# Removal of the filler TensorE matmuls (and their waits) from the projection, differential-attention and output/FFN phases

A Trainium2 kernel in raw Bass, reviewed for correctness before it was run.

## The reference

~~~python
import math
import jax, jax.numpy as jnp
from jax import lax
import numpy as np
D_MODEL = 1024
BATCH = 1
SEQ = 2048
DEPTH = 1
DEC_BATCH = 1
DEC_SEQ = 64
PAST_LEN = 256
CHUNK = 64
N_META = 16
HEAD_DIM = 64
SWA_HEADS = 8
SWA_KV_HEADS = 2
SWA_GROUP = SWA_HEADS // SWA_KV_HEADS
WINDOW = 128
WINDOW_CHUNKS = WINDOW // CHUNK
DIFF_HEADS = 4
DIFF_V_DIM = 2 * HEAD_DIM
SWA_Q_W = SWA_HEADS * HEAD_DIM
SWA_KV_W = SWA_KV_HEADS * HEAD_DIM
DIFF_QK_W = DIFF_HEADS * 2 * HEAD_DIM
DIFF_V_W = DIFF_HEADS * DIFF_V_DIM
PROJ_W = SWA_Q_W + 2 * SWA_KV_W + 2 * DIFF_QK_W + DIFF_V_W
MIX_W = SWA_Q_W + DIFF_V_W
D_FF = -(-8 * D_MODEL // (3 * 256)) * 256
ROPE_THETA = 10000.0
NORM_EPS = 1e-6
Q_BLOCK = 128
ATTN_SCALE = HEAD_DIM ** -0.5
kernel_name = 'hymba_swa_sink_diff_attn_stream_step'
def rms_norm(x, g):
    xf = x.astype(jnp.float32)
    y = xf * lax.rsqrt(jnp.mean(xf * xf, axis=-1, keepdims=True) + NORM_EPS)
    return (y * g.astype(jnp.float32)).astype(x.dtype)
def rotate_half(x):
    x1, x2 = jnp.split(x, 2, axis=-1)
    return jnp.concatenate([-x2, x1], axis=-1)
def rope(x, pos):
    inv = ROPE_THETA ** (-jnp.arange(0, HEAD_DIM, 2, dtype=jnp.float32) / HEAD_DIM)
    ang = pos.astype(jnp.float32)[:, None] * inv[None, :]
    ang = jnp.concatenate([ang, ang], axis=-1)
    shape = (ang.shape[0],) + (1,) * (x.ndim - 3) + (HEAD_DIM,)
    cos = jnp.cos(ang).reshape(shape)
    sin = jnp.sin(ang).reshape(shape)
    xf = x.astype(jnp.float32)
    return (xf * cos + rotate_half(xf) * sin).astype(x.dtype)
def mixer_inputs(h, pos, w_in):
    b, s, _ = h.shape
    z = jnp.einsum('bsd,dp->bsp', h, w_in)
    cuts = [SWA_Q_W, SWA_Q_W + SWA_KV_W, SWA_Q_W + 2 * SWA_KV_W,
            SWA_Q_W + 2 * SWA_KV_W + DIFF_QK_W, SWA_Q_W + 2 * SWA_KV_W + 2 * DIFF_QK_W]
    qa, ka, va, qd, kd, vd = jnp.split(z, cuts, axis=-1)
    qa = rope(qa.reshape(b, s, SWA_HEADS, HEAD_DIM), pos)
    ka = rope(ka.reshape(b, s, SWA_KV_HEADS, HEAD_DIM), pos)
    va = va.reshape(b, s, SWA_KV_HEADS, HEAD_DIM)
    qd = rope(qd.reshape(b, s, DIFF_HEADS, 2, HEAD_DIM), pos)
    kd = rope(kd.reshape(b, s, DIFF_HEADS, 2, HEAD_DIM), pos)
    vd = vd.reshape(b, s, DIFF_HEADS, DIFF_V_DIM)
    return qa, ka, va, qd, kd, vd
def attn_mask(q_idx, k_idx, chunks_back):
    qi = q_idx[..., :, None]
    ki = k_idx[..., None, :]
    qc = qi // CHUNK
    kc = ki // CHUNK
    vis = (ki >= 0) & (kc <= qc)
    if chunks_back is not None:
        vis = vis & (kc > qc - chunks_back)
    meta = jnp.ones(vis.shape[:-1] + (N_META,), dtype=bool)
    return jnp.concatenate([meta, vis], axis=-1)
def sink_attention(q, k, v, mask, sinks):
    s = jnp.einsum('...qhgd,...khd->...hgqk', q, k).astype(jnp.float32) * ATTN_SCALE
    s = jnp.where(mask, s, -jnp.inf)
    sink_col = jnp.broadcast_to(sinks.astype(jnp.float32).reshape(SWA_KV_HEADS, SWA_GROUP, 1, 1),
                                s.shape[:-1] + (1,))
    p = jax.nn.softmax(jnp.concatenate([s, sink_col], axis=-1), axis=-1)[..., :-1]
    return jnp.einsum('...hgqk,...khd->...qhgd', p.astype(v.dtype), v)
def diff_attention(q, k, v, mask, lam, subln_g, lam_init):
    s = jnp.einsum('...qhcd,...khcd->...hcqk', q, k).astype(jnp.float32) * ATTN_SCALE
    s = jnp.where(mask, s, -jnp.inf)
    p = jax.nn.softmax(s, axis=-1)
    w = p[..., 0, :, :] - lam * p[..., 1, :, :]
    o = jnp.einsum('...hqk,...khe->...qhe', w.astype(v.dtype), v)
    return rms_norm(o, subln_g) * (1.0 - lam_init)
def chunk_band(x, x_meta):
    b, s = x.shape[:2]
    nc = s // CHUNK
    xc = x.reshape((b, nc, CHUNK) + x.shape[2:])
    parts = [jnp.broadcast_to(x_meta[:, None], (b, nc) + x_meta.shape[1:])]
    for w in range(WINDOW_CHUNKS - 1, -1, -1):
        pw = [(0, 0)] * xc.ndim
        pw[1] = (w, 0)
        parts.append(jnp.pad(xc, pw)[:, :nc])
    return jnp.concatenate(parts, axis=2)
def swa_prompt(qa, ka, va, ka_m, va_m, sinks):
    b, s = qa.shape[:2]
    nc = s // CHUNK
    q = qa.reshape(b, nc, CHUNK, SWA_KV_HEADS, SWA_GROUP, HEAD_DIM)
    k_band = chunk_band(ka, ka_m)
    v_band = chunk_band(va, va_m)
    c = jnp.arange(nc)
    offs = jnp.arange(WINDOW_CHUNKS - 1, -1, -1)
    j = jnp.arange(CHUNK)
    k_idx = ((c[:, None, None] - offs[None, :, None]) * CHUNK + j[None, None, :]).reshape(nc, WINDOW_CHUNKS * CHUNK)
    q_idx = jnp.arange(s).reshape(nc, CHUNK)
    mask = attn_mask(q_idx, k_idx, WINDOW_CHUNKS)[None, :, None, None]
    o = sink_attention(q, k_band, v_band, mask, sinks)
    return o.reshape(b, s, SWA_Q_W)
def diff_prompt(qd, kd_all, vd_all, lam, subln_g, lam_init):
    b, s = qd.shape[:2]
    nb = s // Q_BLOCK
    frames = jnp.arange(s)
    q_blocks = jnp.moveaxis(qd.reshape((b, nb, Q_BLOCK) + qd.shape[2:]), 1, 0)
    idx_blocks = frames.reshape(nb, Q_BLOCK)
    def block(args):
        q_blk, q_idx = args
        return diff_attention(q_blk, kd_all, vd_all, attn_mask(q_idx, frames, None), lam, subln_g, lam_init)
    o = lax.map(block, (q_blocks, idx_blocks))
    return jnp.moveaxis(o, 0, 1).reshape(b, s, DIFF_V_W)
def mix_out(a, d, w_out):
    return jnp.einsum('bsm,md->bsd', jnp.concatenate([a, d], axis=-1), w_out)
def swiglu(h, w_gate, w_up, w_down):
    g = jnp.einsum('bsd,df->bsf', h, w_gate)
    u = jnp.einsum('bsd,df->bsf', h, w_up)
    return jnp.einsum('bsf,fd->bsd', jax.nn.silu(g) * u, w_down)
def bcast(x, b):
    return jnp.broadcast_to(x, (b,) + x.shape[1:])
def setup_inputs(seed: int = 0) -> dict:
    key = jax.random.key(seed)
    ks = jax.random.split(key, 24)
    nrm = jax.random.normal
    f32 = jnp.float32
    swa_rows = min(WINDOW, PAST_LEN)
    return {
        'x_prompt': nrm(ks[0], (BATCH, SEQ, D_MODEL), f32),
        'x_sample': nrm(ks[1], (DEC_BATCH, DEC_SEQ, D_MODEL), f32),
        'cache_swa_k': nrm(ks[2], (DEPTH, DEC_BATCH, N_META + swa_rows, SWA_KV_HEADS, HEAD_DIM), f32),
        'cache_swa_v': nrm(ks[3], (DEPTH, DEC_BATCH, N_META + swa_rows, SWA_KV_HEADS, HEAD_DIM), f32),
        'cache_diff_k': nrm(ks[4], (DEPTH, DEC_BATCH, N_META + PAST_LEN, DIFF_HEADS, 2, HEAD_DIM), f32),
        'cache_diff_v': nrm(ks[5], (DEPTH, DEC_BATCH, N_META + PAST_LEN, DIFF_HEADS, DIFF_V_DIM), f32),
        'meta_tokens': nrm(ks[6], (N_META, D_MODEL), f32),
        'norm_mix_g': 1.0 + 0.02 * nrm(ks[7], (DEPTH, D_MODEL), f32),
        'w_in': nrm(ks[8], (DEPTH, D_MODEL, PROJ_W), f32) * D_MODEL ** -0.5,
        'attn_sinks': 0.5 * nrm(ks[9], (DEPTH, SWA_HEADS), f32),
        'lambda_q1': 0.1 * nrm(ks[10], (DEPTH, HEAD_DIM), f32),
        'lambda_k1': 0.1 * nrm(ks[11], (DEPTH, HEAD_DIM), f32),
        'lambda_q2': 0.1 * nrm(ks[12], (DEPTH, HEAD_DIM), f32),
        'lambda_k2': 0.1 * nrm(ks[13], (DEPTH, HEAD_DIM), f32),
        'subln_g': 1.0 + 0.02 * nrm(ks[14], (DEPTH, DIFF_V_DIM), f32),
        'w_out': nrm(ks[15], (DEPTH, MIX_W, D_MODEL), f32) * MIX_W ** -0.5,
        'norm_ffn_g': 1.0 + 0.02 * nrm(ks[16], (DEPTH, D_MODEL), f32),
        'w_gate': nrm(ks[17], (DEPTH, D_MODEL, D_FF), f32) * D_MODEL ** -0.5,
        'w_up': nrm(ks[18], (DEPTH, D_MODEL, D_FF), f32) * D_MODEL ** -0.5,
        'w_down': nrm(ks[19], (DEPTH, D_FF, D_MODEL), f32) * D_FF ** -0.5,
        'final_norm_g': 1.0 + 0.02 * nrm(ks[20], (D_MODEL,), f32),
    }
def reference(x_prompt, x_sample, cache_swa_k, cache_swa_v, cache_diff_k, cache_diff_v,
              meta_tokens, norm_mix_g, w_in, attn_sinks, lambda_q1, lambda_k1, lambda_q2, lambda_k2,
              subln_g, w_out, norm_ffn_g, w_gate, w_up, w_down, final_norm_g):
    b, seq = x_prompt.shape[:2]
    db, dseq = x_sample.shape[:2]
    past_len = cache_diff_k.shape[2] - N_META
    swa_rows_s = cache_swa_k.shape[2] - N_META
    swa_rows_p = min(WINDOW, seq)
    pos_meta = jnp.arange(N_META)
    frame_p = jnp.arange(seq)
    frame_s = past_len + jnp.arange(dseq)
    pos_p = N_META + frame_p
    pos_s = N_META + frame_s
    keys_s_swa = jnp.concatenate([past_len - swa_rows_s + jnp.arange(swa_rows_s), frame_s])
    keys_s_diff = jnp.concatenate([jnp.arange(past_len), frame_s])
    mask_s_swa = attn_mask(frame_s, keys_s_swa, WINDOW_CHUNKS)
    mask_s_diff = attn_mask(frame_s, keys_s_diff, None)
    mask_meta = jnp.ones((N_META, N_META), dtype=bool)
    meta_h = meta_tokens[None]
    hp = x_prompt
    hs = x_sample
    p_swa_k, p_swa_v, p_diff_k, p_diff_v = [], [], [], []
    s_swa_k, s_swa_v, s_diff_k, s_diff_v = [], [], [], []
    for l in range(DEPTH):
        lam_init = 0.8 - 0.6 * math.exp(-0.3 * l)
        lam = (jnp.exp(jnp.sum(lambda_q1[l].astype(jnp.float32) * lambda_k1[l].astype(jnp.float32)))
               - jnp.exp(jnp.sum(lambda_q2[l].astype(jnp.float32) * lambda_k2[l].astype(jnp.float32)))
               + lam_init)
        g_mix = norm_mix_g[l]
        qa_m, ka_m, va_m, qd_m, kd_m, vd_m = mixer_inputs(rms_norm(meta_h, g_mix), pos_meta, w_in[l])
        qa, ka, va, qd, kd, vd = mixer_inputs(rms_norm(hp, g_mix), pos_p, w_in[l])
        a_p = swa_prompt(qa, ka, va, ka_m, va_m, attn_sinks[l])
        kd_all = jnp.concatenate([bcast(kd_m, b), kd], axis=1)
        vd_all = jnp.concatenate([bcast(vd_m, b), vd], axis=1)
        d_p = diff_prompt(qd, kd_all, vd_all, lam, subln_g[l], lam_init)
        hp = hp + mix_out(a_p, d_p, w_out[l])
        hp = hp + swiglu(rms_norm(hp, norm_ffn_g[l]), w_gate[l], w_up[l], w_down[l])
        p_swa_k.append(jnp.concatenate([bcast(ka_m, b), ka[:, seq - swa_rows_p:]], axis=1))
        p_swa_v.append(jnp.concatenate([bcast(va_m, b), va[:, seq - swa_rows_p:]], axis=1))
        p_diff_k.append(kd_all)
        p_diff_v.append(vd_all)
        qa_s, ka_s, va_s, qd_s, kd_s, vd_s = mixer_inputs(rms_norm(hs, g_mix), pos_s, w_in[l])
        ksw = jnp.concatenate([cache_swa_k[l], ka_s], axis=1)
        vsw = jnp.concatenate([cache_swa_v[l], va_s], axis=1)
        a_s = sink_attention(qa_s.reshape(db, dseq, SWA_KV_HEADS, SWA_GROUP, HEAD_DIM),
                             ksw, vsw, mask_s_swa, attn_sinks[l]).reshape(db, dseq, SWA_Q_W)
        kds = jnp.concatenate([cache_diff_k[l], kd_s], axis=1)
        vds = jnp.concatenate([cache_diff_v[l], vd_s], axis=1)
        d_s = diff_attention(qd_s, kds, vds, mask_s_diff, lam, subln_g[l], lam_init).reshape(db, dseq, DIFF_V_W)
        hs = hs + mix_out(a_s, d_s, w_out[l])
        hs = hs + swiglu(rms_norm(hs, norm_ffn_g[l]), w_gate[l], w_up[l], w_down[l])
        n_rows = ksw.shape[1]
        s_swa_k.append(jnp.concatenate([ksw[:, :N_META], ksw[:, n_rows - swa_rows_s:]], axis=1))
        s_swa_v.append(jnp.concatenate([vsw[:, :N_META], vsw[:, n_rows - swa_rows_s:]], axis=1))
        s_diff_k.append(kd_s)
        s_diff_v.append(vd_s)
        if l < DEPTH - 1:
            a_m = sink_attention(qa_m.reshape(1, N_META, SWA_KV_HEADS, SWA_GROUP, HEAD_DIM),
                                 ka_m, va_m, mask_meta, attn_sinks[l]).reshape(1, N_META, SWA_Q_W)
            d_m = diff_attention(qd_m, kd_m, vd_m, mask_meta, lam, subln_g[l], lam_init).reshape(1, N_META, DIFF_V_W)
            meta_h = meta_h + mix_out(a_m, d_m, w_out[l])
            meta_h = meta_h + swiglu(rms_norm(meta_h, norm_ffn_g[l]), w_gate[l], w_up[l], w_down[l])
    y_prompt = rms_norm(hp, final_norm_g)
    y_sample = rms_norm(hs, final_norm_g)
    new_p_swa_k = jnp.stack(p_swa_k)
    new_p_swa_v = jnp.stack(p_swa_v)
    new_p_diff_k = jnp.stack(p_diff_k)
    new_p_diff_v = jnp.stack(p_diff_v)
    new_s_swa_k = jnp.stack(s_swa_k)
    new_s_swa_v = jnp.stack(s_swa_v)
    new_s_diff_k = jnp.stack(s_diff_k)
    new_s_diff_v = jnp.stack(s_diff_v)
    return (y_prompt, y_sample, new_p_swa_k, new_p_swa_v, new_p_diff_k, new_p_diff_v,
            new_s_swa_k, new_s_swa_v, new_s_diff_k, new_s_diff_v)
_drawn_inputs = setup_inputs
def setup_inputs(seed=0):
    import zlib
    import numpy as np
    out = dict(_drawn_inputs(seed))
    spreads = {}
    factors = {'attn_sinks': 26.12,
     'lambda_q1': 8.0,
     'subln_g': 5.259,
     'norm_ffn_g': 4.312,
     'final_norm_g': 8.667}
    for name, (base, spread) in spreads.items():
        noise = np.random.default_rng([zlib.crc32(name.encode()), seed]).standard_normal(out[name].shape)
        drawn = base * np.exp(spread * noise) if base else spread * noise
        out[name] = __import__('jax').numpy.asarray(drawn.astype(out[name].dtype))
    for name, factor in factors.items():
        out[name] = (out[name] * factor).astype(out[name].dtype)
    return out
~~~

## The kernel before

This version passed the check below.

Parts that the change does not touch are left out, as marked.

~~~python
import math
from contextlib import ExitStack
import numpy as np
import concourse.bass as bass
from concourse import mybir
f32 = mybir.dt.float32
f16 = mybir.dt.float16
bf16 = mybir.dt.bfloat16
i32 = mybir.dt.int32
ACT = mybir.ActivationFunctionType
ALU = mybir.AluOpType
AX = mybir.AxisListType
RMAX = bass.bass_isa.ReduceOp.max
P = 128
D = 1024
KC = D // P
SEQ = 2048
META = 16
DEC = 64
PAST = 256
HD = 64
HS = 8
KVS = 2
GRP = HS // KVS
HDIF = 4
HC = 2 * HDIF
VD = 2 * HD
FF = 2816
WIN = 128
CH = 64
EPS = 1e-6
PROJ = 2304
NT = SEQ // P
TS = NT
NTT = NT + 1
C_QA, C_KA, C_VA, C_QD, C_KD, C_VD = 0, 512, 640, 768, 1280, 1792
NQ = HS + HC
LAM_INIT = 0.8 - 0.6 * math.exp(-0.3 * 0)
XSC = 256.0
MROW = 32768.0
NKT = NT + 4
VW = VD + 1
WCH = 1408
class Prog:
    def __init__(self, nc, dram, ctx):
        self.nc, self.dram, self.ctx, self.sems = nc, dram, ctx, []
    def sb(self, name, shape, dt, ctx=None):
        return (ctx or self.ctx).enter_context(self.nc.sbuf_tensor(name, shape, dt))
    def ps(self, name, shape, dt, ctx):
        return ctx.enter_context(self.nc.psum_tensor(name, shape, dt))
    def sem(self, name):
        self.sems.append(self.nc.alloc_semaphore(name=name))
# ... lines 53 to 77 left out
NSC = 34
V_COUNT = {0: 0, 1: 1, 2: 1, 3: 1, 4: 2, 5: 3}
SVW = HD + 1
WRING = 3
CACHED_AT = (2, 3, 4)
WO_AT = 5
XK_AT, CT_AT, XV_AT = 8, 11, 13
def diff_views(WHL):
# ... lines 86 to 90 left out
    QL = [part[4 + n].rearrange("p (q h d) -> p q h d", q=4, h=HC) for n in range(2)]
# ... lines 92 to 112 left out
W_SLICES = 6
def phase_project(g, KV, WHL, K1, VH, VL):
    nc, dram = g.nc, g.dram
    with ExitStack() as ctx:
        WH, WL = (WHL[:, n * KC * PROJ:(n + 1) * KC * PROJ].rearrange("p (k n) -> p k n", k=KC) for n in range(2))
        X = g.sb("x_tile", [P, D], f32, ctx)
        CS = [g.sb(f"cos_sin{n}", [P, 2 * HD], f32, ctx) for n in range(2)]
        NHL = g.sb("norm_hi_lo", [P, 2 * D], f16, ctx)
        NH, NL = NHL[:, 0:D], NHL[:, D:2 * D]
        XT = [[g.sb(f"normT_{h}{n}", [P, KC, P], f16, ctx) for h in ("hi", "lo")] for n in range(2)]
        Z = g.sb("z_tile", [P, PROJ], f32, ctx)
        KN = g.sb("k_split", [P, HC, P], f16, ctx)
        ST = g.sb("row_stats", [P, 8], f32, ctx)
        QH = [g.sb(f"q_hi_hi{n}", [P, HS, P], f16, ctx) for n in range(2)]
        QW = [g.sb(f"wqT_hi_hi{n}", [P, HS, P], f16, ctx) for n in range(2)]
        QLW = [g.sb(f"wq_lo_max{n}", [P, HS, HD + 2], f16, ctx) for n in range(2)]
        Q2 = g.sb("wqT_lo_max", [HD + 2, HS, P], f16, ctx)
        KW = [g.sb(f"wkT{n}", [P, KVS, 2 * P], f16, ctx) for n in range(WRING)]
        KW2 = [g.sb(f"wkT_max{n}", [HD + 2, KVS, 2 * P], f16, ctx) for n in range(WRING)]
        KNW = g.sb("wk_split", [P, KVS, P], f16, ctx)
        VO = [g.sb(f"wv_own{n}", [P, 2, KVS, SVW], f16, ctx) for n in range(WRING)]
        VB = [g.sb(f"wv_before{n}", [P, 2, KVS, SVW], f16, ctx) for n in range(WRING)]
        PF = [g.sb(f"wp{n}", [P, GRP, P], f32, ctx) for n in range(2)]
        PH = [g.sb(f"wp_hi{n}", [P, GRP, P], f16, ctx) for n in range(2)]
        PL = [g.sb(f"wp_lo{n}", [P, GRP, P], f16, ctx) for n in range(2)]
        AO = g.sb("wout", [P, HS * HD], f32, ctx)
        SINK = g.sb("sinks", [P, HS], f32, ctx)
        MX = g.sb("wrow_max", [P, HS], f32, ctx)
        MU = g.sb("wrow_max_used", [P, 3, HS], f32, ctx)
        SX = [g.sb(f"wsink_exps{n}", [P, 2, HS], f32, ctx) for n in range(2)]
        DN = g.sb("wden", [P, 4, GRP], f32, ctx)
        W32 = KV[:, 0:2 * KC * PROJ].bitcast(f32).rearrange("p (k n) -> p k n", k=KC)
        LV = QW[0][:, 0:4, :].rearrange("p h n -> p (h n)").bitcast(f32).rearrange("p (n d) -> p n d", n=4)
        LP = QW[0][:, 4:6, :].rearrange("p h n -> p (h n)").bitcast(f32).rearrange("p (n d) -> p n d", n=2)
        wide = lambda T: T[:, :, :].rearrange("p h n -> p (h n)") if T.dtype == f32 else T[:, :, :].rearrange("p h n -> p (h n)").bitcast(f32)
        CA = [(wide(T)[:, a:b], name, c) for T, a, b, name, c in (
# ... lines 149 to 151 left out
        CM_PARTS = [wide(PF[0]), wide(PF[1]), wide(QW[1]), wide(KW[0]), wide(KW[1]), wide(QH[0])[:, 0:416]]
        GM = g.sb("gain_mix", [P, KC], f32, ctx)
        MK = g.sb("max_by_chunk", [P, KC], f32, ctx)
        MC = g.sb("cache_max", [P, 6], f32, ctx)
        TI = g.sb("tmp_int", [P, 2], i32, ctx)
        CM = g.sb("max_row_const", [2, P], f16, ctx)
        tail = NTT * HDIF * VW
        flat = lambda T: T[:, :, :].rearrange("p h n -> p (h n)")[:, 0:768]
        RT = lambda j, n: ((flat(KN), flat(QH[1]))[n] if j == 0 else VH[:, tail + 768 * n:tail + 768 * (n + 1)]).bitcast(f32)
        KNC = PL[0][:, 0:KVS, :]
        QO = VL[:, tail:tail + HS * P].rearrange("p (h n) -> p h n", h=HS)
        QLD = VL[:, tail + HS * P:tail + HS * P + HS * HD].rearrange("p (h d) -> p h d", h=HS)
        CT = K1[:, :, CT_AT * P:(CT_AT + 2) * P].bitcast(f32)
        WB = [CT, K1[:, :, (CT_AT + 2) * P:(CT_AT + 4) * P].bitcast(f32)]
        K1C, K2D, Q1D, QLDF = diff_views(WHL)
        at = (3 + NKT + 8) * HC * P + HC * (HD + 2)
        LAST = WHL[:, at:at + 2 * HS * HD].bitcast(f32)
        rows_out = lambda j: AO[:, :] if j < NT else LAST
        CR = AO[:, 0:2 * KVS * HD]
        TT = [g.ps(f"turn_ps{n}", [P, 1024], f16, ctx) for n in range(2)]
        ZP = [g.ps(f"z_ps{n}", [P, 512], f32, ctx) for n in range(2)]
        MP = g.ps("wmax_ps", [P, 512], f32, ctx)
        SP = [g.ps(f"ws_ps{n}", [P, 512], f32, ctx) for n in range(2)]
        OP = g.ps("wo_ps", [P, 512], f32, ctx)
        tb = TransposeBanks()
        SC = g.SC
# ... lines 178 to 211 left out
        INIT = 17
        with nc.Block() as block:
            @block.sync
            def _(sp):
# ... lines 216 to 219 left out
                def load_cs(j):
                    if j > 1:
                        sp.wait_ge(rot_mul, 5 * (j - 1))
                    sp.dma_start(CS[j % 2][:, :], dram["cos_sin"][rows(j), :]).then_inc(cs_in[j % 2], 16)
                def store_z(j):
                    sp.wait_ge(rot_add, 5 * j + 5)
                    sp.wait_ge(v_ok, 3 * j + 3)
                    t = tile_at(j)
                    if j == 0:
# ... lines 229 to 307 left out
                sp.dma_start(GM[:, :], dram["norm_mix_g"]).then_inc(small_in, 16)
                sp.dma_start(g.ident[:, :], dram["ident"]).then_inc(small_in, 16)
                sp.dma_start(LV, dram["lambdas"].rearrange("a n d -> a (n d)").broadcast_to([P, 4 * HD])
                             .rearrange("p (n d) -> p n d", n=4)).then_inc(small_in, 16)
# ... lines 312 to 368 left out
            def _(pool):
# ... lines 370 to 381 left out
                def rotary_add(j, k):
                    n = 256 if k in (1, 4) else 384
                    pool.wait_ge(rot_mul, 5 * j + k + 1)
                    nc.gpsimd.tensor_tensor(Z[:, 384 * k:384 * k + n], Z[:, 384 * k:384 * k + n],
                                            RT(j, (5 * j + k) % 2)[:, 0:n], ALU.add).then_inc(rot_add, 1)
# ... lines 387 to 408 left out
            def _(dve):
# ... lines 410 to 435 left out
                def rotary(j, k):
# ... lines 437 to 450 left out
                    cos = CS[j % 2][:, 0:HD].unsqueeze(1).broadcast_to([P, n // HD, HD])
                    src = ZP[k % 2][:, 0:n].rearrange("p (h d) -> p h d", d=HD)
                    dst = Z[:, 384 * k:384 * k + n].rearrange("p (h d) -> p h d", d=HD)
                    tmp = RT(j, m % 2)[:, 0:n].rearrange("p (h d) -> p h d", d=HD)
                    nc.vector.scalar_tensor_tensor(dst, src, col(S_ZI), cos, ALU.mult, ALU.mult)
                    H2 = HD // 2
                    for half in range(2):
                        sin = CS[j % 2][:, HD + half * H2:HD + (half + 1) * H2].unsqueeze(1).broadcast_to([P, n // HD, H2])
                        last = nc.vector.scalar_tensor_tensor(tmp[:, :, half * H2:(half + 1) * H2],
                                                              src[:, :, (1 - half) * H2:(2 - half) * H2],
                                                              col(S_ZI), sin, ALU.mult, ALU.mult)
                    last.then_inc(rot_mul, 1)
                def q_lo_window(j):
                    dve.wait_ge(qh_ok, 2 * j + 1)
# ... lines 465 to 505 left out
                def maxima(j):
                    Q = QLW[j % 2]
# ... lines 508 to 528 left out
                def normalise(j, kv):
# ... lines 530 to 535 left out
                    O = OP[:, 0:GRP * SVW].rearrange("p (h e) -> p h e", h=GRP)
# ... lines 537 to 553 left out
                def scan_w_out(m):
                    for n in range(2):
                        dve.wait_ge(wo_in[n], 16 * (m // 2 + 1))
                        nc.vector.tensor_reduce(g.MO[:, 8 * (m + n):8 * (m + n) + 8].unsqueeze(2), WB[n], AX.X, ALU.max,
                                                apply_absolute_value=True).then_inc(wo_scanned, 1)
                def w_out_max():
                    wo_link = Chain(dve, wo_step)
# ... lines 561 to 563 left out
                    wo_link(nc.vector.tensor_scalar(g.MO[:, 4 * KC:8 * KC], g.MO[:, 4 * KC:8 * KC], g.SG[:, :], None, ALU.mult))
                    nc.vector.tensor_reduce(g.MA[:, 0:1], g.MO[:, :], AX.X, ALU.max, apply_absolute_value=True)
                    nc.vector.tensor_reduce(g.MA[:, 1:2], g.GF[:, :], AX.X, ALU.max, apply_absolute_value=True).then_inc(wo_local, 1)
                link = Chain(dve, dve_step)
                def weight_lo(n):
# ... lines 569 to 583 left out
                def weight_max():
                    for k in range(KC):
                        dve.wait_ge(w_in[k], 16)
                        last = nc.vector.tensor_reduce(MK[:, k:k + 1], W32[:, k, :], AX.X, ALU.max, apply_absolute_value=True)
                        if k == KC - 1:
                            link(last)
# ... lines 590 to 592 left out
                    nc.vector.tensor_reduce(col(S_MXW), MK[:, :], AX.X, ALU.max,
                                            apply_absolute_value=True).then_inc(max_local, 1)
                def weight_scale():
                    dve.wait_ge(max_all, 1)
# ... lines 597 to 602 left out
                def cache_max():
                    dve.wait_ge(rows_in, 16 * len(CA))
                    for n, part in enumerate(CM_PARTS):
                        last = nc.vector.tensor_reduce(MC[:, n:n + 1], part, AX.X, ALU.max, apply_absolute_value=True)
                    link(last)
                    nc.vector.tensor_reduce(col(S_MXC), MC[:, :], AX.X, ALU.max).then_inc(max_local, 1)
# ... lines 609 to 703 left out
            def _(act):
# ... lines 705 to 718 left out
                def values_out(j, k):
                    lo, hi = {1: (C_VA, C_QD), 4: (C_VD, 1920), 5: (1920, PROJ)}[k]
                    act.wait_ge(z_ok, 6 * j + k + 1)
                    if k < 5:
                        act.wait_ge(rot_mul, 5 * j + k + 1)
                    if j:
                        act.wait_ge(kv_lo, j)
                        act.wait_ge(stored, z_stores(j - 1))
                    nc.scalar.activation(Z[:, lo:hi], ZP[k % 2][:, lo - 384 * k:hi - 384 * k], ACT.Copy, scale=col(S_ZI)).then_inc(v_ok, 1)
                def q_hi(j, part):
                    if j:
# ... lines 730 to 736 left out
                def split_hi(j):
                    act.wait_ge(rot_add, 5 * j + 5)
                    act.wait_ge(v_ok, 3 * j + 3)
                    if j:
                        act.wait_ge(kwt_ok, j)
# ... lines 742 to 810 left out
                def exps(j, u):
                    S = SP[u % 2][:, :].rearrange("p (h n) -> p h n", h=GRP)
# ... lines 813 to 904 left out
            def _(pe):
# ... lines 906 to 911 left out
                def turn(out, src, n, done):
                    for k in range(n):
                        last = nc.tensor.transpose(out[:, k * P:(k + 1) * P], src(k), g.ident[:, :])
                    last.then_inc(done, 1)
                def x_transposes(j):
# ... lines 917 to 934 left out
                def product(j, k):
                    n = 6 * j + k - 2
                    if n >= 0:
                        jb, kb = divmod(n, 6)
                        if kb < 5:
                            pe.wait_ge(rot_mul, 5 * jb + kb + 1)
                        if kb in (1, 4, 5):
                            pe.wait_ge(v_ok, 3 * jb + V_COUNT[kb])
                    out = ZP[k % 2][:, 0:384]
                    c = slice(384 * k, 384 * (k + 1))
                    for kc in range(KC):
                        xh, xl = XT[j % 2][0][:, kc, :], XT[j % 2][1][:, kc, :]
                        nc.tensor.matmul(out, xh, WH[:, kc, c], start=kc == 0, stop=False)
                        nc.tensor.matmul(out, xh, WL[:, kc, c], start=False, stop=False)
                        last = nc.tensor.matmul(out, xl, WH[:, kc, c], start=False, stop=kc == KC - 1)
                    last.then_inc(z_ok, 1)
                def keep_busy(n):
                    pe.wait_ge(rot_mul, 5 * NTT)
                    pe.wait_ge(v_ok, 3 * NTT)
                    for _ in range(n):
                        nc.tensor.matmul(ZP[0][:, 0:P], g.ident[:, :], g.ident[:, :], start=True, stop=True)
                def row_max(j, r):
                    if r == 0:
                        pe.wait_ge(qw_out, j + 1)
                        pe.wait_ge(kw_out, j + 2)
                    if 4 * j + r:
                        pe.wait_ge(red_ok, 4 * j + r)
                    for n in range(2):
                        h = 2 * r + n
                        last = nc.tensor.matmul(MP[:, 2 * P * n:2 * P * (n + 1)], QW[j % 2][:, h, :], KW[j % WRING][:, h // GRP, :],
                                                start=True, stop=True)
                    last.then_inc(mx_ok, 1)
                def q2T(j):
                    pe.wait_ge(m_ok, j + 1)
                    out = bank(("Q2", j))
                    for h in range(HS):
                        last = nc.tensor.transpose(out[0:HD + 2, h * P:(h + 1) * P], QLW[j % 2][:, h, :], g.ident[:, :])
                    last.then_inc(q2t_ok, 1)
                def scores(j, u):
# ... lines 974 to 979 left out
                    h, c = slice(GRP * kv, GRP * kv + GRP), slice(P * part, P * part + P)
                    nc.tensor.matmul(SP[u % 2][:, :], KW[j % WRING][:, kv, c], QW[j % 2][:, h, :], start=True, stop=False)
                    nc.tensor.matmul(SP[u % 2][:, :], KW2[j % WRING][:, kv, c], Q2[:, h, :], start=False, stop=True).then_inc(s_ok, 1)
                def values(j, u):
                    kv, part = u // 2, u % 2
# ... lines 985 to 992 left out
                    V = (VB, VO)[part][j % WRING]
                    for h in range(GRP):
                        out = OP[:, h * SVW:(h + 1) * SVW]
                        lead = part == 0 and h == 0
                        nc.tensor.matmul(out, PH[u % 2][:, h, :], V[:, 0, kv, :], start=lead, stop=False, skip_group_check=True)
                        nc.tensor.matmul(out, PH[u % 2][:, h, :], V[:, 1, kv, :], start=False, stop=False, skip_group_check=True)
                        last = nc.tensor.matmul(out, PL[u % 2][:, h, :], V[:, 0, kv, :], start=False, stop=part == 1,
                                                skip_group_check=True)
                    last.then_inc(av_ok, 1)
                pe.wait_ge(small_in, 48)
# ... lines 1003 to 1010 left out
                for j in range(1, NTT + 2):
# ... lines 1012 to 1023 left out
                        scores(j - 2, 0)
                        scores(j - 2, 1)
                    if now and j > 1:
                        product(j, 1)
                    if one:
                        row_max(j - 1, 0)
                        diff_k_transposes(j - 1)
                    if now:
                        product(j, 2)
                    if j == NTT:
                        keep_busy(16)
                    if one:
                        row_max(j - 1, 1)
                    if j == NTT:
                        keep_busy(16)
                        row_max(j - 1, 2)
                        diff_q_transposes(j - 1)
                        row_max(j - 1, 3)
                    if two:
                        if j > NTT:
                            keep_busy(16)
                        values(j - 2, 0)
                        values(j - 2, 1)
                        scores(j - 2, 2)
                        scores(j - 2, 3)
                        if j > NTT:
                            keep_busy(16)
                    if now:
                        product(j, 3)
                    if one and now:
                        row_max(j - 1, 2)
                        diff_q_transposes(j - 1)
                    if j == NTT:
                        q2T(j - 1)
                        keep_busy(12)
                    if j in CACHED_AT:
                        cached_transposes(CACHED_AT.index(j))
                    if now:
                        product(j, 4)
                    if one and now:
                        row_max(j - 1, 3)
                    if two:
                        values(j - 2, 2)
                        if j == NTT:
                            keep_busy(16)
                        values(j - 2, 3)
                    if j + 1 < NTT:
                        x_transposes(j + 1)
                    if now:
                        product(j, 5)
                    if one and now:
                        q2T(j - 1)
                keep_busy(64)
LAG = 3
RING = 5
NPIECE_SLOTS = 6
AHEAD = 8
POOL_FULL = (0, 1, 2)
META_COPIES = 5
META_ROWS = META_COPIES * META
META_LO = slice(META_ROWS - META, META_ROWS)
class Unit:
# ... lines 1086 to 1131 left out
class DiffPlan:
# ... lines 1133 to 1166 left out
    def place_pieces(self):
        w = [0.35 if u.cols == P else 1.4 for u in self.units]
        T = [0.0]
# ... lines 1170 to 1222 left out
def phase_differential(g, WHL, K1, VH, VL):
# ... lines 1224 to 1226 left out
    with ExitStack() as ctx:
# ... lines 1228 to 1232 left out
        PF = {b: g.sb(f"dp_{b[0]}{b[1]}", [P, w], f32, ctx) for b, w in widths.items()}
        PH = {b: g.sb(f"dp_hi_{b[0]}{b[1]}", [P, w], f16, ctx) for b, w in widths.items()}
        PL = {b: g.sb(f"dp_lo_{b[0]}{b[1]}", [P, w], f16, ctx) for b, w in widths.items() if b[0] != "meta"}
        K1M = g.sb("meta_k_copies", [P, HC, META_ROWS], f16, ctx)
        K2M = g.sb("meta_k2_copies", [HD + 2, HC, META_ROWS], f16, ctx)
        VM = g.sb("meta_v_stack", [META_ROWS, HDIF * VW], f16, ctx)
        MP_ = g.sb("drow_max_parts", [P, AHEAD, 4, 2, NPIECE_SLOTS], f32, ctx)
        MX = [g.sb(f"drow_max{n}", [P, 4, 2], f32, ctx) for n in range(2)]
        RD = g.sb("dden", [P, 3, 4], f32, ctx)
        O1 = g.sb("dfirst", [P, 4, VD], f32, ctx)
        OD = [g.sb(f"ddiff{n}", [P, 4, VD], f32, ctx) for n in range(2)]
        SQ = g.sb("dsquares", [P, 4, VD], f32, ctx)
        RS = [g.sb(f"dstats{n}", [P, 3, 4], f32, ctx) for n in range(2)]
        CO = g.sb("dconsts", [P, 8], f32, ctx)
        EX = g.sb("exponents", [P, 2], f32, ctx)
        TI = g.sb("tmp_int2", [P, 2], i32, ctx)
        MB = [g.ps(f"dmax_ps{n}", [P, 512], f32, ctx) for n in range(2)]
        SP = [g.ps(f"ds_ps{n}", [P, 512], f32, ctx) for n in range(2)]
        OP = [g.ps(f"do_ps{c}", [P, 2, 512], f32, ctx) for c in range(2)]
        SC = g.SC
# ... lines 1253 to 1269 left out
        END = K + LAG + 6
        with nc.Block() as block:
# ... lines 1272 to 1345 left out
            def _(dve):
# ... lines 1347 to 1362 left out
                def maxima(gr):
                    q, hc, Q = slice(0, gr.nq), slice(2 * gr.h, 2 * gr.h + 2), QL[gr.stage % 2]
                    M = MX[gr.index % 2]
# ... lines 1366 to 1384 left out
                def ratio(gr, c):
# ... lines 1386 to 1388 left out
                    O = OP[c][:, 0:banks, 0:per * VW].rearrange("p b (q e) -> p b q e", q=per)
                    R = [RD[:, n, 0:gr.nq].rearrange("p (b q) -> p b q", b=banks) for n in range(3)]
# ... lines 1391 to 1453 left out
            def _(act):
# ... lines 1455 to 1460 left out
                def exps(u):
# ... lines 1462 to 1464 left out
                    for dst in (PH, PF):
                        for rows, n in u.parts if u.kind != "meta" or dst is PF else ((slice(0, META_ROWS), slice(0, P)),):
                            view = lambda T: T[rows, 0:u.cols].rearrange("p (j n) -> p j n", n=P)[:, :, n]
                            last = nc.scalar.activation(view(dst[u.buf]), view(SP[u.k % 2]), ACT.Exp,
                                                        scale=SC[rows, S_SC:S_SC + 1])
                    last.then_inc(e_ok, 1)
# ... lines 1471 to 1485 left out
            def _(pe):
# ... lines 1487 to 1490 left out
                def max_piece(p):
                    bank_free(p.before)
                    hc = 2 * p.g.h + p.c
                    for q, at, key, w in p.runs:
                        last = nc.tensor.matmul(MB[p.bank][:, at:at + w], Q1[p.g.stage % 2][:, hc, q * P:(q + 1) * P],
                                                keys1(hc, key, w), start=True, stop=True)
                    last.then_inc(mx_ok, 1)
                def q2T(gr):
# ... lines 1499 to 1502 left out
                    for c in range(2):
                        for q in range(gr.nq):
                            last = nc.tensor.transpose(out[0:HD + 2, (c * gr.nq + q) * P:(c * gr.nq + q + 1) * P],
                                                       QL[gr.stage % 2][:, q, 2 * gr.h + c, :], g.ident[:, :])
                    last.then_inc(t2_ok, 1)
                def scores(u):
# ... lines 1509 to 1518 left out
                    if u.kind == "meta":
                        pe.wait_ge(km_ok, 2)
                        out = SP[u.k % 2][0:META_ROWS, :]
                        nc.tensor.matmul(out, K1M[:, hc, :], Q1[gr.stage % 2][:, hc, :], start=True, stop=False)
                        nc.tensor.matmul(out, K2M[:, hc, :], Q2[gr.index % 2][:, u.c, :], start=False, stop=True).then_inc(s_ok, 1)
                        return
                    for t, at, q, n in u.blocks:
                        out = SP[u.k % 2][:, at:at + n * P]
                        nc.tensor.matmul(out, keys1(hc, t * P, P), Q1[gr.stage % 2][:, hc, q * P:(q + n) * P],
                                         start=True, stop=False)
                        last = nc.tensor.matmul(out, K2[:, hc, t * P:(t + 1) * P], Q2[gr.index % 2][:, u.c, q * P:(q + n) * P],
                                                start=False, stop=True)
                    last.then_inc(s_ok, 1)
                def values(u):
# ... lines 1533 to 1540 left out
                    if u.kind == "meta":
                        pe.wait_ge(vm_in, 48)
                        for q in range(gr.nq):
                            last = nc.tensor.matmul(OP[u.c][:, q // 2, (q % 2) * VW:(q % 2 + 1) * VW],
                                                    PH[u.buf][0:META_ROWS, q * P:(q + 1) * P], VM[:, gr.h * VW:(gr.h + 1) * VW],
                                                    start=q % 2 == 0, stop=False, skip_group_check=True)
                        last.then_inc(av_ok, 1)
                        return
                    for t, at, q0, n in u.blocks:
                        for q in range(q0, q0 + n):
                            out = OP[u.c][:, q // 2, (q % 2) * VW:(q % 2 + 1) * VW]
                            ph, pl = (B[u.buf][r, at + (q - q0) * P:at + (q - q0 + 1) * P] for B in (PH, PL))
                            lead = first and q % 2 == 0
                            nc.tensor.matmul(out, ph, vt(VH, t, gr.h, r), start=lead, stop=False, skip_group_check=True)
                            nc.tensor.matmul(out, ph, vt(VL, t, gr.h, r), start=False, stop=False, skip_group_check=True)
                            last = nc.tensor.matmul(out, pl, vt(VH, t, gr.h, r), start=False,
                                                    stop=u.k == plan.last[gr.index, u.c], skip_group_check=True)
                    last.then_inc(av_ok, 1)
                pe.wait_ge(q_in[0], q_loads(0))
# ... lines 1560 to 1570 left out
                        if p.g.stage > seen:
                            seen = p.g.stage
                            pe.wait_ge(q_in[seen % 2], q_loads(seen))
                        max_piece(p)
                    nxt = plan.starts(k + 4)
                    if nxt is not None:
                        q2T(groups[nxt])
                    if k >= LAG:
                        values(units[k - LAG])
                for _ in range(96):
                    nc.tensor.matmul(SP[0][:, 0:P], g.ident[:, :], g.ident[:, :], start=True, stop=True)
DSC = 512.0
NTOK = SEQ + DEC
TB = 6
TBW = NTOK // TB
PAIRS = FF // (2 * P)
NORM_BEHIND = 2
YS = 2 * NTT
OUT_Y = 2 * NTT
(F_G, F_GI, F_ACT, F_CU, F_D, F_YI) = range(6)
def phase_output_ffn(g, WOR, U, H, N2):
    nc, dram, GF = g.nc, g.dram, g.GF
    with ExitStack() as ctx:
# ... lines 1594 to 1596 left out
        WO, WOL = (WOR[:, n * kd:(n + 1) * kd].rearrange("p (k n) -> p k n", k=KC) for n in range(2))
        view = lambda T, at, n, dt: T[:, at:at + n].bitcast(dt) if dt is f32 else T[:, at:at + n]
        F = [view(U, 4096 * w, 4096, f32).rearrange("p (k n) -> p k n", k=KC) for w in range(2)]
        b1, b3 = 8192, 8192 + 6144 + 2048
        M = view(U, b1, 2048, f32)
        SH, SL = U[:, b1 + 2048:b1 + 3072], U[:, b1 + 3072:b1 + 4096]
        mt = lambda at: U[:, at:at + KC * P].rearrange("p (k n) -> p k n", k=KC)
        MT = [[mt(b3), mt(b3 + 1024)], [mt(b1 + 4096), mt(b1 + 5120)]]
        NH, NL = U[:, b3 + 2048:b3 + 3072], U[:, b3 + 3072:b3 + 4096]
        fh = lambda at: U[:, at:at + 2048].rearrange("p (k n) -> p k n", k=KC)
        FH, FL = [fh(b1), fh(b1 + 4096)], [fh(b1 + 2048), fh(b1 + 6144)]
        DW = [view(U, b3 + 2048 * f, 2048, f32) for f in range(2)]
        AH, AL = (WOR[:, 2 * NTOK * n:2 * NTOK * (n + 1)].rearrange("p (f n) -> p f n", f=2) for n in range(2))
        at = 4 * NTOK
        DH, DL = (WOR[:, at + 2 * D * n:at + 2 * D * (n + 1)].rearrange("p (f n) -> p f n", f=2) for n in range(2))
        at += 4 * D
        SI, AF = ([view(WOR, at + 2 * TBW * (2 * n + f), 2 * TBW, f32) for f in range(2)] for n in range(2))
        ST = g.sb("h_stats", [P, 8], f32, ctx)
        FS = g.sb("final_stats", [P, 3, NTT], f32, ctx)
        PS = g.sb("pair_scales", [P, PAIRS, 6], f32, ctx)
        GS = [g.sb(f"gain_scaled{n}", [P, KC], f32, ctx) for n in range(2)]
        ML = g.sb("pair_max", [P, 4], f32, ctx)
        ME = g.sb("pair_max_all", [P, 4], f32, ctx)
        FE = g.sb("pair_fields", [P, 12], f32, ctx)
        FI = g.sb("pair_fields_int", [P, 6], i32, ctx)
        TM = [g.ps(f"mixT_ps{n}", [P, KC * P], f16, ctx) for n in range(2)]
        TN = [g.ps(f"hnT_ps{n}", [P, KC * P], f16, ctx) for n in range(2)]
        YO = [[g.ps(f"y_ps{n}{m}", [P, 512], f32, ctx) for m in range(2)] for n in range(2)]
        YP = [YO[0][0], YO[0][1], YO[1][0], YO[1][1]]
        GP = [[T[:, :].bitcast(f32) for T in TT] for TT in (TM, TN)]
        SC = g.SC
# ... lines 1628 to 1642 left out
        Y = [F[n // 2][:, 4 * (n % 2):4 * (n % 2) + 4, :].rearrange("p k n -> p (k n)") for n in range(4)]
        SQ = FH[0][:, 0:4, :].rearrange("p k n -> p (k n)").bitcast(bf16)
        GN = DW[0]
# ... lines 1646 to 1652 left out
        with nc.Block() as block:
# ... lines 1654 to 1727 left out
            def _(dve):
# ... lines 1729 to 1741 left out
                def residual(i, n):
# ... lines 1743 to 1745 left out
                    out = hrow(i)[:, half[n]]
                    nc.vector.scalar_tensor_tensor(out, YO[n][0][:, :], col(S_OA), out, ALU.mult, ALU.add).then_inc(a_ok, 1)
                    dve.wait_ge(a_ok, 2 * i + n + 1)
                    nc.vector.scalar_tensor_tensor(out, YO[n][1][:, :], col(S_OD), out, ALU.mult, ALU.add).then_inc(ho_ok, 1)
                def norm_lo(i):
                    dve.wait_ge(nh_ok, i + 1)
# ... lines 1752 to 1757 left out
                def max_gate_up(i, w):
# ... lines 1759 to 1761 left out
                    last = nc.vector.tensor_reduce(ML[:, w:w + 1], F[w].rearrange("p k n -> p (k n)"), AX.X, ALU.max,
                                                   apply_absolute_value=True)
                    if w == 1:
                        last.then_inc(gu_max, 1)
                def max_down(i):
                    if i:
                        dve.wait_ge(d_sc, i)
                    for f in range(2):
                        dve.wait_ge(d_in[f], 16 * (i + 1))
                        last = nc.vector.tensor_reduce(ML[:, 2 + f:3 + f], DW[f], AX.X, ALU.max, apply_absolute_value=True)
                    last.then_inc(d_max, 1)
                fe = lambda c: FE[:, c:c + 1]
# ... lines 1774 to 2000 left out
            def _(pe):
                def mixT(i):
# ... lines 2003 to 2006 left out
                    for src_, dst in ((SH, TM[0]), (SL, TM[1])):
                        for k in range(KC):
                            last = nc.tensor.transpose(dst[:, k * P:(k + 1) * P], src_[:, k * P:(k + 1) * P], g.ident[:, :])
                    last.then_inc(tm_ok, 1)
                def normT(i):
# ... lines 2012 to 2015 left out
                    for src_, dst in ((NH, TN[0]), (NL, TN[1])):
                        for k in range(KC):
                            last = nc.tensor.transpose(dst[:, k * P:(k + 1) * P], src_[:, k * P:(k + 1) * P], g.ident[:, :])
                    last.then_inc(tn_ok, 1)
                def product(i, n):
# ... lines 2021 to 2025 left out
                    for m in range(2):
                        for k in range(4 * m, 4 * m + 4):
                            hi, lo = MT[i % 2][0][:, k, :], MT[i % 2][1][:, k, :]
                            out = YO[n][m][:, :]
                            nc.tensor.matmul(out, hi, WO[:, k, half[n]], start=k % 4 == 0, stop=False)
                            nc.tensor.matmul(out, hi, WOL[:, k, half[n]], start=False, stop=False)
# ... lines 2032 to 2050 left out
                    if y >= 4:
                        pe.wait_ge(h_ok, y - 3)
                    out = YP[(2 * t + n) % 4][0:rows, :]
                    for f in range(2):
                        ah, al = (A[:, f, t * P:t * P + rows] for A in (AH, AL))
                        nc.tensor.matmul(out, ah, DH[:, f, half[n]], start=f == 0, stop=False)
                        nc.tensor.matmul(out, ah, DL[:, f, half[n]], start=False, stop=False)
                        last = nc.tensor.matmul(out, al, DH[:, f, half[n]], start=False, stop=f == 1)
                    last.then_inc(y_ok, 1)
                def keep_busy(n):
                    for _ in range(n):
                        nc.tensor.matmul(YO[1][1][:, 0:P], g.ident[:, :], g.ident[:, :], start=True, stop=True)
                def first_product():
                    pe.wait_ge(mt_hi, 1)
                    pe.wait_ge(mt_lo, 1)
                    for k in range(KC):
                        pe.wait_ge(wo_lo, k + 1)
                        hi, lo = MT[0][0][:, k, :], MT[0][1][:, k, :]
                        for n in range(2):
                            out = YO[n][k // 4][:, :]
                            nc.tensor.matmul(out, hi, WO[:, k, half[n]], start=k % 4 == 0, stop=False)
                            nc.tensor.matmul(out, hi, WOL[:, k, half[n]], start=False, stop=False)
                            last = nc.tensor.matmul(out, lo, WO[:, k, half[n]], start=False, stop=k % 4 == 3)
                            if k == KC - 1:
                                last.then_inc(yo_ok, 1)
                keep_busy(64)
                mixT(0)
                keep_busy(8)
                for i in range(NTT):
                    if i:
                        product(i, 0)
                    else:
                        first_product()
                    if i < NT:
                        mixT(i + 1)
                    if i:
                        product(i, 1)
# ... lines 2088 to 2105 left out
def build(nc, dram):
    g = Prog(nc, dram, ExitStack())
    with g.ctx:
        g.SC = g.sb("scales", [P, NSC], f32)
        g.AI4 = g.sb("inverse_scale4", [P, 4], f32)
        g.ident = g.sb("identity", [P, P], f16)
        g.q1 = nc.dram_tensor("qT_scratch", (NTT * P, HC * P), f16).ap()
        g.ql = nc.dram_tensor("q_lo_scratch", (NTT * P, HC * HD), f16).ap()
        g.xk = nc.dram_tensor("cached_kT_scratch", (P, HC * 3 * P), f16).ap()
        g.xv = [nc.dram_tensor(f"cached_v_scratch{n}", (P, 3 * HDIF * VW), f16).ap() for n in range(2)]
        g.mix = nc.dram_tensor("mix_scratch", (NTT * P, D), f32).ap()
# ... lines 2117 to 2119 left out
        with ExitStack() as att:
            nk, nv = HC * NTT * P, NKT * HDIF * VW
            KV = g.sb("keys_values", [P, nk + 2 * nv], f16, att)
            K1 = KV[:, 0:nk].rearrange("p (h n) -> p h n", h=HC)
            VH, VL = KV[:, nk:nk + nv], KV[:, nk + nv:nk + 2 * nv]
            WHL = g.sb("w_in_hi_lo", [P, 2 * KC * PROJ], f16, att)
            g.q_in, g.ql_in = ([nc.alloc_semaphore(name=f"carry_{m}{n}") for n in range(2)] for m in ("q1_in", "ql_in"))
            g.k2_in = [nc.alloc_semaphore(name=f"carry_k2_in{n}") for n in range(3)]
            g.ao_stored = [nc.alloc_semaphore(name=f"carry_ao_stored{n}") for n in range(KVS)]
            g.kc_in, g.v_in = (nc.alloc_semaphore(name=f"carry_{m}") for m in ("cached_kT_in", "cached_v_in"))
# ... lines 2130 to 2133 left out
        H = g.sb("residual_rows", [P, NTT * D], f32)
        N2 = [g.sb(f"ffn_inT_{h}", [P, KC, NTOK], f16) for h in ("hi", "lo")]
        WOR = g.sb("w_out_halves", [P, 2 * KC * D], f16)
        U = g.sb("tail_buffers", [P, 8192 + 6144 + 2048 + 4096], f16)
        phase_output_ffn(g, WOR, U, H, N2)
_OUT = [("y_prompt", (SEQ, D), (1, SEQ, D)), ("y_sample", (DEC, D), (1, DEC, D)),
# ... lines 2140 to 2156 left out
def kernel(**inputs):
# ... lines 2158 to 2160 left out
    rows = [a["x_prompt"][0], a["x_sample"][0], a["meta_tokens"],
            np.zeros((NTT * P - SEQ - DEC - META, D), np.float32)]
    arrays = {"x": np.concatenate(rows, axis=0), "cos_sin": _tables(), "ident": np.eye(P, dtype=np.float16),
              "lambdas": np.stack([a[n] for n in ("lambda_q1", "lambda_k1", "lambda_q2", "lambda_k2")], axis=1)}
    for n in ("cache_swa_k", "cache_swa_v", "cache_diff_k", "cache_diff_v", "w_in", "attn_sinks",
# ... lines 2166 to 2171 left out
    dram = {n: nc.dram_tensor(f"in_{n}", v.shape, mybir.dt.from_np(v.dtype), kind="ExternalInput").ap()
            for n, v in arrays.items()}
    for n, shape, _ in _OUT:
        dram[n] = nc.dram_tensor(f"out_{n}", shape, f32, kind="ExternalOutput").ap()
# ... lines 2176 to 2179 left out
~~~

## The change

The earlier version issued identity-by-identity matmuls into spare PSUM banks wherever TensorE would otherwise idle, to keep its clock gate open. This version removes every one of them: the `keep_busy` helpers and their calls in `phase_project` and `phase_output_ffn`, and the 96 trailing matmuls in `phase_differential`. The real products, transposes, scores and value sums keep their order and their semaphores. TensorE's instruction stream becomes shorter, and no result depends on the removed work.

~~~diff
--- before.py
+++ after.py
@@ -947,13 +947,8 @@
                         nc.tensor.matmul(out, xh, WH[:, kc, c], start=kc == 0, stop=False)
                         nc.tensor.matmul(out, xh, WL[:, kc, c], start=False, stop=False)
                         last = nc.tensor.matmul(out, xl, WH[:, kc, c], start=False, stop=kc == KC - 1)
                     last.then_inc(z_ok, 1)
-                def keep_busy(n):
-                    pe.wait_ge(rot_mul, 5 * NTT)
-                    pe.wait_ge(v_ok, 3 * NTT)
-                    for _ in range(n):
-                        nc.tensor.matmul(ZP[0][:, 0:P], g.ident[:, :], g.ident[:, :], start=True, stop=True)
                 def row_max(j, r):
                     if r == 0:
                         pe.wait_ge(qw_out, j + 1)
                         pe.wait_ge(kw_out, j + 2)
@@ -1029,52 +1024,40 @@
                         row_max(j - 1, 0)
                         diff_k_transposes(j - 1)
                     if now:
                         product(j, 2)
-                    if j == NTT:
-                        keep_busy(16)
                     if one:
                         row_max(j - 1, 1)
-                    if j == NTT:
-                        keep_busy(16)
                         row_max(j - 1, 2)
                         diff_q_transposes(j - 1)
                         row_max(j - 1, 3)
                     if two:
-                        if j > NTT:
-                            keep_busy(16)
                         values(j - 2, 0)
                         values(j - 2, 1)
                         scores(j - 2, 2)
                         scores(j - 2, 3)
-                        if j > NTT:
-                            keep_busy(16)
                     if now:
                         product(j, 3)
                     if one and now:
                         row_max(j - 1, 2)
                         diff_q_transposes(j - 1)
                     if j == NTT:
                         q2T(j - 1)
-                        keep_busy(12)
                     if j in CACHED_AT:
                         cached_transposes(CACHED_AT.index(j))
                     if now:
                         product(j, 4)
                     if one and now:
                         row_max(j - 1, 3)
                     if two:
                         values(j - 2, 2)
-                        if j == NTT:
-                            keep_busy(16)
                         values(j - 2, 3)
                     if j + 1 < NTT:
                         x_transposes(j + 1)
                     if now:
                         product(j, 5)
                     if one and now:
                         q2T(j - 1)
-                keep_busy(64)
 LAG = 3
 RING = 5
 NPIECE_SLOTS = 6
 AHEAD = 8
@@ -1576,10 +1559,8 @@
                     if nxt is not None:
                         q2T(groups[nxt])
                     if k >= LAG:
                         values(units[k - LAG])
-                for _ in range(96):
-                    nc.tensor.matmul(SP[0][:, 0:P], g.ident[:, :], g.ident[:, :], start=True, stop=True)
 DSC = 512.0
 NTOK = SEQ + DEC
 TB = 6
 TBW = NTOK // TB
@@ -2056,11 +2037,8 @@
                         nc.tensor.matmul(out, ah, DH[:, f, half[n]], start=f == 0, stop=False)
                         nc.tensor.matmul(out, ah, DL[:, f, half[n]], start=False, stop=False)
                         last = nc.tensor.matmul(out, al, DH[:, f, half[n]], start=False, stop=f == 1)
                     last.then_inc(y_ok, 1)
-                def keep_busy(n):
-                    for _ in range(n):
-                        nc.tensor.matmul(YO[1][1][:, 0:P], g.ident[:, :], g.ident[:, :], start=True, stop=True)
                 def first_product():
                     pe.wait_ge(mt_hi, 1)
                     pe.wait_ge(mt_lo, 1)
                     for k in range(KC):
@@ -2072,11 +2050,9 @@
                             nc.tensor.matmul(out, hi, WOL[:, k, half[n]], start=False, stop=False)
                             last = nc.tensor.matmul(out, lo, WO[:, k, half[n]], start=False, stop=k % 4 == 3)
                             if k == KC - 1:
                                 last.then_inc(yo_ok, 1)
-                keep_busy(64)
                 mixT(0)
-                keep_busy(8)
                 for i in range(NTT):
                     if i:
                         product(i, 0)
                     else:
~~~

## The check

The check is the build for the chip, then a run in the instruction-level simulator with its race detector on. The run must end, and the outputs must be finite and agree with the reference within bounds. The ways it can end:

A. it passes
B. a data race: two accesses to the same memory (SBUF, PSUM or DRAM) that nothing orders, a PSUM bank conflict among them
C. a semaphore race: a wait that different increments can meet, or an increment or clear that is not ordered with a wait and can change what the wait sees
D. deadlock or hang: instructions wait on each other for ever, whether the build finds the cycle, the simulator stops, or the run times out
E. NaN or inf turns up in an output or on the way
F. wrong values: finite, but they differ from the reference by more than the check allows
G. a read of memory that was never written or still holds another tile's data, or an access out of bounds
H. the build refuses the kernel: no space, an operand or instruction that the hardware rules do not allow, or a check of the builder such as low-precision accumulation
I. the chip stops the program with an error

## The review, before the run

**What goes away.** Every removed matmul multiplies `g.ident` by `g.ident` into `ZP[0][:, 0:P]`, `SP[0][:, 0:P]` or `YO[1][1][:, 0:P]` with `start=True, stop=True`. None carries `then_inc`, so no semaphore count changes and no wait can starve. The only synchronisation lost is two waits in the first helper: `pe.wait_ge(rot_mul, 5 * NTT)` and `pe.wait_ge(v_ok, 3 * NTT)`. Removing these two waits cannot deadlock, but it can expose an access that relied on them.

**The two lost waits (least trusted place).** At `j == NTT` they preceded `row_max(j - 1, 1)`, the last q transposes and `values(j - 2, ...)`. Their direct purpose was to protect `ZP[0]` from being overwritten while DVE's `rotary` or ACT's `values_out` still read it. No write to `ZP` follows `product(NTT - 1, 5)` any more, so that purpose is gone.

They could also have ordered later work indirectly. Before the first removed call TensorE has already run `row_max(NTT - 1, 0)`, with `pe.wait_ge(kw_out, j + 2)`, and `diff_k_transposes(NTT - 1)`. Both need the split keys of the last tile. `split_hi(NTT - 1)` starts with `act.wait_ge(rot_add, 5 * j + 5)` and `act.wait_ge(v_ok, 3 * j + 3)`, which are 5·NTT and 3·NTT. Each `rot_add` follows `pool.wait_ge(rot_mul, 5 * j + k + 1)`. Both facts therefore already reach TensorE transitively through the key chain. Some bodies on that chain are not shown, but the split keys cannot be transposed before they are made.

**ZP reuse inside the loop.** `product` has its own guards, `rot_mul >= 5*jb + kb + 1` and `v_ok >= 3*jb + V_COUNT[kb]`, for the use two products earlier. They are unchanged.

**Phase boundaries.** PSUM is handed from one phase's tensors to the next. The earlier phase 3 opened with `keep_busy(64)` writing `YO[1][1]` with no wait at all and passed the race detector, so the block boundary itself orders the phases. TensorE now ends phase 1 on `values(NTT - 1, 3)` and phase 2 on `values` of the last unit. Both increment `av_ok`, and the normalisation that reads `OP` needs them.

**PSUM written bits and unwritten reads.** The skill's PSUM page says a first matmul clears the written bits over the bank and the quadrants it writes, so removing `start=True` matmuls could matter if a later group relied on that clear.
- `product` starts with `start=kc == 0`.
- Differential scores start their own group, and the value sums use `lead` or `q % 2 == 0`.
- `first_product` uses `start=k % 4 == 0` over 512 columns of all four `YO` banks before `residual` reads them.
- Window `values` starts at `part == 0 and h == 0` on all 128 partitions.

No reader of `ZP`, `SP` or `YO` relied on the filler's 128 columns, since the real matmuls write what they read.

**Phase 3 start.** `mixT(0)` uses `TM` and its own waits, and `first_product` waits on `mt_hi`, `mt_lo` and `wo_lo`. Nothing used the filler as a delay in place of a wait.

**Names.** All visible `keep_busy` calls in both functions are deleted along with the definitions. A call in an omitted line would raise a NameError at build, but the omitted PE lines are stated to be untouched and unrelated. `g.ident` remains in use for transposes.

**Timing.** Per the skill's TensorE page, idle windows drop the array back to half clock. That affects speed only. Shifted timing could reveal a latent unordered pair only if the detector depended on actual overlap.

**Numerics.** No real operand, scale or accumulation order changes.

Chances: A 0.94, B 0.025, C 0.01, D 0.005, E 0.002, F 0.005, G 0.003, H 0.008, I 0.002.

Forecast: A

## The result

The version deadlocked.

~~~text
DeadlockException: Deadlock detected!
simulate(): machine quiescent with 13 timeline(s) still parked — deadlock:
  core 0 I-1084: parked on SemWait { wait: SyncWait { sync_type: semaphore, id: 129, ant_name: Some("p1_z"), wait_mode: sem_ge_imm, wait_value: Some(10), wait_reg: None }, receive_overhead_ns: 11 }
  core 0 I-120: parked on SemWait { wait: SyncWait { sync_type: semaphore, id: 139, ant_name: Some("p1_dq_lo"), wait_mode: sem_ge_imm, wait_value: Some(2), wait_reg: None }, receive_overhead_ns: 0 }
  core 0 I-3070: parked on SemWait { wait: SyncWait { sync_type: semaphore, id: 129, ant_name: Some("p1_z"), wait_mode: sem_ge_imm, wait_value: Some(11), wait_reg: None }, receive_overhead_ns: 4 }
  core 0 I-4721: parked on DeviceAcquire { device: Engine { engine: PE, component: WAIT_STAGE }, role: OTHER, parts: DeviceParts { mask: 65535, mode: 0 } }
  core 0 I-4721: parked on SemWait { wait: SyncWait { sync_type: semaphore, id: 153, ant_name: Some("p1_wreduced"), wait_mode: sem_ge_imm, wait_value: Some(3), wait_reg: None }, receive_overhead_ns: 29 }
  core 0 I-4722: parked on DeviceAcquire { device: Engine { engine: PE, component: WAIT_STAGE }, role: OTHER, parts: DeviceParts { mask: 65535, mode: 0 } }
  core 0 I-4724: parked on DeviceAcquire { device: Engine { engine: PE, component: WAIT_STAGE }, role: OTHER, parts: DeviceParts { mask: 65535, mode: 0 } }
  core 0 I-525: parked on SemWait { wait: SyncWait { sync_type: semaphore, id: 130, ant_name: Some("p1_rot_mul"), wait_mode: sem_ge_imm, wait_value: Some(9), wait_reg: None }, receive_overhead_ns: 35 }
  core 0 I-527: parked on DeviceAcquire { device: Engine { engine: Pool, component: WAIT_STAGE }, role: OTHER, parts: DeviceParts { mask: 65535, mode: 0 } }
  core 0 I-529: parked on DeviceAcquire { device: Engine { engine: Pool, component: WAIT_STAGE }, role: OTHER, parts: DeviceParts { mask: 65535, mode: 0 } }
  core 0 I-531: parked on DeviceAcquire { device: Engine { engine: Pool, component: WAIT_STAGE }, role: OTHER, parts: DeviceParts { mask: 65535, mode: 0 } }
  core 0 I-533: parked on DeviceAcquire { device: Engine { engine: Pool, component: WAIT_STAGE }, role: OTHER, parts: DeviceParts { mask: 65535, mode: 0 } }
  Core 0: DVE waits for PE, PE waits for DVE.
  Core 0: DVE is stuck at I-1084 (EventSemaphore, just before kernel.py:455): p1_z (Sem129) is 9 and must be >= 10. PE I-4748 (Matmult, kernel.py:949) would add 1, but comes 26 instructions after I-4721, where PE is stuck; 92 more instructions would add to it.
[cut]
~~~

## The repair

A later version passed the same check. Against the failing version:

~~~diff
--- before.py
+++ after.py
@@ -1021,18 +1021,19 @@
                     if now and j > 1:
                         product(j, 1)
                     if one:
                         row_max(j - 1, 0)
                         diff_k_transposes(j - 1)
                     if now:
                         product(j, 2)
                     if one:
                         row_max(j - 1, 1)
+                    if j == NTT:
                         row_max(j - 1, 2)
                         diff_q_transposes(j - 1)
                         row_max(j - 1, 3)
                     if two:
                         values(j - 2, 0)
                         values(j - 2, 1)
                         scores(j - 2, 2)
                         scores(j - 2, 3)
                     if now:
~~~

## Why

**The fault.** One of the removed `if j == NTT:` lines guarded more than the filler. In the earlier version it read `if j == NTT:`, `keep_busy(16)`, `row_max(j - 1, 2)`, `diff_q_transposes(j - 1)`, `row_max(j - 1, 3)`. The change deletes the guard and the filler call but keeps the three real calls at their old indentation. The statement above them is now `if one:` with `row_max(j - 1, 1)`, so the three calls join that body. They then run on every trip where `one` holds, not only on the trip `j == NTT`. On trips where `now` also holds, they are issued again further down, under `if one and now:`.

**Order on TensorE at j = 1.**
- Before: `row_max(0, 1)`, `product(1, 3)`, `row_max(0, 2)`, `diff_q_transposes(0)`, `product(1, 4)`, `row_max(0, 3)`.
- After: `row_max(0, 1)`, `row_max(0, 2)`, `diff_q_transposes(0)`, `row_max(0, 3)`, and only then `product(1, 3)`.

**The arithmetic of the message.**
- `row_max` waits with `pe.wait_ge(red_ok, 4 * j + r)`. A wait value of 3 can only be tile 0, r = 3, which is trip j = 1. TensorE is parked on `p1_wreduced` >= 3. The identification with `red_ok` is inferred from this match, since the declaration is left out.
- `row_max(0, 2)` comes earlier on TensorE and needs 2, so the semaphore stands at exactly 2.
- `product` increments `z_ok` once per call. The value 9 means six products of tile 0 plus `product(1, 0)` to `product(1, 2)`. The tenth increment is `product(1, 3)`, which comes after the blocked `row_max(0, 3)` in TensorE's order.
- VectorE is stuck just before line 455, the first `scalar_tensor_tensor` of `rotary`, waiting for `p1_z` >= 10. That is `rotary(1, 3)`.
- The VectorE order lies in omitted lines. Since VectorE is stopped there with `p1_wreduced` still below 3, and the tool says that TensorE waits for VectorE, the third reduction must come after `rotary(1, 3)`.

So TensorE at `row_max(0, 3)` waits for a reduction behind `rotary(1, 3)`, and `rotary(1, 3)` waits for `product(1, 3)` behind `row_max(0, 3)`. Neither can move.

Two of the other parked waits fit this. `p1_z` >= 11 fits `values_out(1, 4)`, as 6·1 + 4 + 1. `p1_rot_mul` >= 9 fits `rotary_add(1, 3)`, as 5·1 + 3 + 1. The tool's 92 further increments also agree: 17 tiles times 6 products is 102, less 9 done and the tenth.

**The repair.** Its one added line, `if j == NTT:`, stands before the three calls. They are again issued early only on the trip `j == NTT`. At j = 1 `product(1, 3)` again precedes `row_max(0, 2)` and `row_max(0, 3)`. This restores the earlier order and cures the cause. All the filler matmuls and both dropped waits stay removed and the version passes, so they had no part in the fault.

**Not settled.** The definitions of `one`, `now` and `two` are in omitted lines. What the duplicated `row_max` and `diff_q_transposes` would have done to counts such as `mx_ok`, had the hang not come first, was not run. The rest of the tool's message is cut.

## On a chip

The same instruction streams would hang a chip: TensorE and VectorE each stop at a wait whose increment lies behind the other's wait. This rests on the code and the tool's message, and on the Trainium skill's "Debugging Trainium Hangs", which lists an unsatisfiable set of semaphore waits among the usual causes of a kernel hang; no chip run is shown.

## The review in hindsight

The step that went wrong is "None carries `then_inc`, so no semaphore count changes and no wait can starve". No increment was lost, but a wait can also starve when its call moves ahead of a call that the increment depends on. The step assumed that only filler calls and their own guards had been removed. The review named "the last q transposes" in their earlier place, at `j == NTT`, and did not ask which block holds them in the new version.

The diff showed otherwise. Beneath the removed `if j == NTT:` and `keep_busy(16)` stand three unmarked lines, `row_max(j - 1, 2)`, `diff_q_transposes(j - 1)` and `row_max(j - 1, 3)`, at the same indentation as `row_max(j - 1, 1)` under `if one:`. A few lines further down the same two `row_max` calls and the transposes appear again under `if one and now:`, so an ordinary trip would issue them twice. Writing out TensorE's call list for j = 1 would have shown `row_max(0, 3)`, which waits for `red_ok` >= 3, ahead of `product(1, 3)`.

The conclusion that the two lost waits and the filler matmuls were unnecessary was right: the repaired version passes without them.

## What to carry to other kernels

When a change deletes an `if` line in Python, check whether every line of its body went with it; unmarked lines that remain silently join the block above when that block has the same indentation. Then write out each engine's call list for one ordinary trip, before and after, and look for calls that moved or now occur twice. A call that moves ahead of another on one engine can close a cycle of waits even when no semaphore line was edited.
